# Gather of expert output rows by token: bounds-checked indirect DMA with a masked weight table

A Trainium2 kernel in raw Bass, reviewed for correctness before it was run.

## The reference

~~~python
import jax, jax.numpy as jnp
from jax import lax
import numpy as np
D_MODEL = 1024
BATCH = 1
SEQ = 128
DEPTH = 1
DEC_BATCH = 1
DEC_SEQ = 256
PAST_LEN = 128
GRID_W = 64
D_MIX = D_MODEL
D_RNN = D_MIX // 2
D_FOURIER = D_MIX - D_RNN
RNN_HEADS = 8
RNN_HEAD_DIM = D_RNN // RNN_HEADS
CONV_W = 4
CONV_LEFT = 2
RG_C = 8.0
FOURIER_GROUPS = 4
FOURIER_GROUP_DIM = D_FOURIER // FOURIER_GROUPS
D_IN = 2 * D_RNN + D_FOURIER
N_GROUPS = 4
EXPERTS_PER_GROUP = 4
N_EXPERTS = N_GROUPS * EXPERTS_PER_GROUP
TOP_K = 2
D_EXPERT = D_MODEL // 2
ALPHA = (2.0 * DEPTH) ** 0.25
BETA = (8.0 * DEPTH) ** -0.25
LN_EPS = 1e-5
N_MOD = 6
kernel_name = "hybrid_rglru_fnet_hmoe_flow_step"
def layer_norm(x, g, b):
    xf = x.astype(jnp.float32)
    mu = jnp.mean(xf, axis=-1, keepdims=True)
    var = jnp.mean(jnp.square(xf - mu), axis=-1, keepdims=True)
    y = (xf - mu) * lax.rsqrt(var + LN_EPS)
    return (y * g.astype(jnp.float32) + b.astype(jnp.float32)).astype(x.dtype)
def pos_embed_2d(n, d, dtype):
    rows = n // GRID_W
    r = jnp.repeat(jnp.arange(rows, dtype=jnp.float32), GRID_W)
    col = jnp.tile(jnp.arange(GRID_W, dtype=jnp.float32), rows)
    q = d // 4
    freqs = 1.0 / (10000.0 ** (jnp.arange(q, dtype=jnp.float32) / q))
    ar = r[:, None] * freqs[None]
    ac = col[:, None] * freqs[None]
    emb = jnp.concatenate([jnp.sin(ar), jnp.cos(ar), jnp.sin(ac), jnp.cos(ac)], axis=-1)
    return emb.astype(dtype)
def centred_conv(x, w, b):
    n = x.shape[1]
    xp = jnp.pad(x, ((0, 0), (CONV_LEFT, CONV_W - 1 - CONV_LEFT), (0, 0)))
    out = xp[:, 0:n] * w[0]
    for k in range(1, CONV_W):
        out = out + xp[:, k:k + n] * w[k]
    return out + b
def block_diag(x, w, b):
    bsz, n, _ = x.shape
    xh = x.reshape(bsz, n, RNN_HEADS, RNN_HEAD_DIM)
    y = jnp.einsum('bnhi,hij->bnhj', xh, w).reshape(bsz, n, D_RNN)
    return y + b
def _lin_combine(left, right):
    a1, b1 = left
    a2, b2 = right
    return a1 * a2, a2 * b1 + b2
def rglru_scan(x, wa, ba, wi, bi, lam, h0, reverse):
    xf = x.astype(jnp.float32)
    r = jax.nn.sigmoid(block_diag(x, wa, ba).astype(jnp.float32))
    i = jax.nn.sigmoid(block_diag(x, wi, bi).astype(jnp.float32))
    log_a = -RG_C * r * jax.nn.softplus(-lam.astype(jnp.float32))
    a = jnp.exp(log_a)
    mult = jnp.sqrt(-jnp.expm1(2.0 * log_a))
    bt = mult * i * xf
    h0f = h0.astype(jnp.float32)
    if reverse:
        bt = bt.at[:, -1].add(a[:, -1] * h0f)
    else:
        bt = bt.at[:, 0].add(a[:, 0] * h0f)
    _, h = lax.associative_scan(_lin_combine, (a, bt), axis=1, reverse=reverse)
    final = h[:, 0] if reverse else h[:, -1]
    return h.astype(x.dtype), final.astype(x.dtype)
def rglru_bidir(x, wa, ba, wi, bi, lam, h0):
    hf, sf = rglru_scan(x, wa[0], ba[0], wi[0], bi[0], lam[0], h0[:, 0], False)
    hb, sb = rglru_scan(x, wa[1], ba[1], wi[1], bi[1], lam[1], h0[:, 1], True)
    return hf + hb, jnp.stack([sf, sb], axis=1)
def fourier_mix(x, w, b):
    bsz, n, _ = x.shape
    xg = x.reshape(bsz, n, FOURIER_GROUPS, FOURIER_GROUP_DIM).astype(jnp.float32)
    f = jnp.fft.fft2(xg, axes=(1, 3), norm='ortho').real.astype(x.dtype)
    y = jnp.einsum('bngi,gij->bngj', f, w).reshape(bsz, n, D_FOURIER)
    return y + b
def hier_moe(h, wg, bg, we, be, w_gate, w_up, w_down):
    bsz, n, d = h.shape
    t = h.reshape(bsz * n, d)
    ntok = t.shape[0]
    pg = jax.nn.softmax((t @ wg + bg).astype(jnp.float32), axis=-1)
    g = jnp.argmax(pg, axis=-1)
    p_top = jnp.take_along_axis(pg, g[:, None], axis=-1)
    le = (t @ we + be).astype(jnp.float32).reshape(ntok, N_GROUPS, EXPERTS_PER_GROUP)
    le_g = jnp.take_along_axis(le, g[:, None, None], axis=1)[:, 0]
    pe = jax.nn.softmax(le_g, axis=-1)
    v, idx = lax.top_k(pe, TOP_K)
    v = v / jnp.sum(v, axis=-1, keepdims=True)
    w_k = p_top * v
    eidx = g[:, None] * EXPERTS_PER_GROUP + idx
    comb = jnp.sum(jax.nn.one_hot(eidx, N_EXPERTS, dtype=jnp.float32) * w_k[..., None], axis=1)
    hg = jnp.einsum('td,edf->tef', t, w_gate)
    hu = jnp.einsum('td,edf->tef', t, w_up)
    hid = jax.nn.silu(hg) * hu * comb[..., None].astype(t.dtype)
    out = jnp.einsum('tef,efd->td', hid, w_down)
    return out.reshape(bsz, n, d)
def trunk_layer(x, mod, h0, p):
    sh1, sc1, g1, sh2, sc2, g2 = [mod[:, k, None, :] for k in range(N_MOD)]
    h = x * (1.0 + sc1) + sh1
    u = h @ p['w_in']
    xr = u[..., :D_RNN]
    gr = u[..., D_RNN:2 * D_RNN]
    xf = u[..., 2 * D_RNN:]
    xr = centred_conv(xr, p['conv_w'], p['conv_b'])
    yr, states = rglru_bidir(xr, p['rg_wa'], p['rg_ba'], p['rg_wi'], p['rg_bi'], p['rg_lam'], h0)
    yr = yr * jax.nn.gelu(gr)
    yf = fourier_mix(xf, p['fn_w'], p['fn_b'])
    mix = jnp.concatenate([yr, yf], axis=-1) @ p['w_out']
    x = layer_norm(ALPHA * x + g1 * mix, p['ln1_g'], p['ln1_b'])
    h2 = x * (1.0 + sc2) + sh2
    y2 = hier_moe(h2, p['router_g_w'], p['router_g_b'], p['router_e_w'], p['router_e_b'],
                  p['ex_w_gate'], p['ex_w_up'], p['ex_w_down'])
    x = layer_norm(ALPHA * x + g2 * y2, p['ln2_g'], p['ln2_b'])
    return x, states
def setup_inputs(seed: int = 0) -> dict:
    key = jax.random.key(seed)
    ks = jax.random.split(key, 40)
    f32 = jnp.float32
    def nrm(k, shape, s):
        return jax.random.normal(k, shape, f32) * s
    lam_u = jax.random.uniform(ks[13], (DEPTH, 2, D_RNN), f32, 0.9, 0.999)
    return {
        'x_prompt': nrm(ks[0], (BATCH, SEQ, D_MODEL), 1.0),
        'x_sample': nrm(ks[1], (DEC_BATCH, DEC_SEQ, D_MODEL), 1.0),
        'state_rglru': nrm(ks[2], (DEC_BATCH, DEPTH, 2, D_RNN), 0.5),
        'c': nrm(ks[3], (DEC_BATCH, D_MODEL), 1.0),
        'c_ctx': nrm(ks[4], (D_MODEL,), 1.0),
        'ln_in_g': 1.0 + nrm(ks[5], (D_MODEL,), 0.02),
        'ln_in_b': nrm(ks[6], (D_MODEL,), 0.02),
        'w_ada': nrm(ks[7], (DEPTH, D_MODEL, N_MOD * D_MODEL), 0.5 * D_MODEL ** -0.5),
        'b_ada': nrm(ks[8], (DEPTH, N_MOD * D_MODEL), 0.02),
        'w_in': nrm(ks[9], (DEPTH, D_MODEL, D_IN), D_MODEL ** -0.5),
        'conv_w': nrm(ks[10], (DEPTH, CONV_W, D_RNN), CONV_W ** -0.5),
        'conv_b': nrm(ks[11], (DEPTH, D_RNN), 0.02),
        'rg_wa': nrm(ks[12], (DEPTH, 2, RNN_HEADS, RNN_HEAD_DIM, RNN_HEAD_DIM), RNN_HEAD_DIM ** -0.5),
        'rg_ba': nrm(ks[14], (DEPTH, 2, D_RNN), 0.02),
        'rg_wi': nrm(ks[15], (DEPTH, 2, RNN_HEADS, RNN_HEAD_DIM, RNN_HEAD_DIM), RNN_HEAD_DIM ** -0.5),
        'rg_bi': nrm(ks[16], (DEPTH, 2, D_RNN), 0.02),
        'rg_lam': jnp.log(lam_u) - jnp.log1p(-lam_u),
        'fn_w': nrm(ks[17], (DEPTH, FOURIER_GROUPS, FOURIER_GROUP_DIM, FOURIER_GROUP_DIM), FOURIER_GROUP_DIM ** -0.5),
        'fn_b': nrm(ks[18], (DEPTH, D_FOURIER), 0.02),
        'w_out': nrm(ks[19], (DEPTH, D_MIX, D_MODEL), BETA * D_MIX ** -0.5),
        'ln1_g': 1.0 + nrm(ks[20], (DEPTH, D_MODEL), 0.02),
        'ln1_b': nrm(ks[21], (DEPTH, D_MODEL), 0.02),
        'router_g_w': nrm(ks[22], (DEPTH, D_MODEL, N_GROUPS), D_MODEL ** -0.5),
        'router_g_b': nrm(ks[23], (DEPTH, N_GROUPS), 0.01),
        'router_e_w': nrm(ks[24], (DEPTH, D_MODEL, N_EXPERTS), D_MODEL ** -0.5),
        'router_e_b': nrm(ks[25], (DEPTH, N_EXPERTS), 0.01),
        'ex_w_gate': nrm(ks[26], (DEPTH, N_EXPERTS, D_MODEL, D_EXPERT), D_MODEL ** -0.5),
        'ex_w_up': nrm(ks[27], (DEPTH, N_EXPERTS, D_MODEL, D_EXPERT), D_MODEL ** -0.5),
        'ex_w_down': nrm(ks[28], (DEPTH, N_EXPERTS, D_EXPERT, D_MODEL), BETA * D_EXPERT ** -0.5),
        'ln2_g': 1.0 + nrm(ks[29], (DEPTH, D_MODEL), 0.02),
        'ln2_b': nrm(ks[30], (DEPTH, D_MODEL), 0.02),
    }
def reference(x_prompt, x_sample, state_rglru, c, c_ctx, ln_in_g, ln_in_b, w_ada, b_ada, w_in,
              conv_w, conv_b, rg_wa, rg_ba, rg_wi, rg_bi, rg_lam, fn_w, fn_b, w_out, ln1_g, ln1_b,
              router_g_w, router_g_b, router_e_w, router_e_b, ex_w_gate, ex_w_up, ex_w_down,
              ln2_g, ln2_b):
    n_lat = x_sample.shape[1]
    xp = layer_norm(x_prompt, ln_in_g, ln_in_b)
    xs = layer_norm(x_sample + pos_embed_2d(n_lat, D_MODEL, x_sample.dtype)[None], ln_in_g, ln_in_b)
    silu_c = jax.nn.silu(c)
    silu_ctx = jax.nn.silu(c_ctx)[None]
    new_states = []
    for l in range(DEPTH):
        p = {
            'w_in': w_in[l], 'conv_w': conv_w[l], 'conv_b': conv_b[l],
            'rg_wa': rg_wa[l], 'rg_ba': rg_ba[l], 'rg_wi': rg_wi[l], 'rg_bi': rg_bi[l], 'rg_lam': rg_lam[l],
            'fn_w': fn_w[l], 'fn_b': fn_b[l], 'w_out': w_out[l], 'ln1_g': ln1_g[l], 'ln1_b': ln1_b[l],
            'router_g_w': router_g_w[l], 'router_g_b': router_g_b[l],
            'router_e_w': router_e_w[l], 'router_e_b': router_e_b[l],
            'ex_w_gate': ex_w_gate[l], 'ex_w_up': ex_w_up[l], 'ex_w_down': ex_w_down[l],
            'ln2_g': ln2_g[l], 'ln2_b': ln2_b[l],
        }
        mod_ctx = (silu_ctx @ w_ada[l] + b_ada[l]).reshape(1, N_MOD, D_MODEL)
        mod_lat = (silu_c @ w_ada[l] + b_ada[l]).reshape(-1, N_MOD, D_MODEL)
        h0_ctx = jnp.zeros((xp.shape[0], 2, D_RNN), xp.dtype)
        xp, st_ctx = trunk_layer(xp, mod_ctx, h0_ctx, p)
        new_states.append(st_ctx)
        xs, _ = trunk_layer(xs, mod_lat, state_rglru[:, l], p)
    new_state_rglru = jnp.stack(new_states, axis=1)
    return (xp, xs, new_state_rglru)
_drawn_inputs = setup_inputs
def setup_inputs(seed=0):
    import zlib
    import numpy as np
    out = dict(_drawn_inputs(seed))
    spreads = {}
    factors = {'state_rglru': 6.233,
     'rg_ba': 8.0,
     'rg_bi': 6.576,
     'fn_b': 25.2,
     'ln1_g': 2.905,
     'ln1_b': 2.694,
     'router_g_b': 21.77,
     'router_e_b': 41.8,
     'ln2_g': 8.628,
     'ln2_b': 8.138}
    for name, (base, spread) in spreads.items():
        noise = np.random.default_rng([zlib.crc32(name.encode()), seed]).standard_normal(out[name].shape)
        drawn = base * np.exp(spread * noise) if base else spread * noise
        out[name] = __import__('jax').numpy.asarray(drawn.astype(out[name].dtype))
    for name, factor in factors.items():
        out[name] = (out[name] * factor).astype(out[name].dtype)
    return out
~~~

## The kernel before

This version passed the check below.

Parts that the change does not touch are left out, as marked.

~~~python
from contextlib import ExitStack
import numpy as np
import concourse.bass as bass
from concourse import mybir
F32 = mybir.dt.float32
F32R = mybir.dt.float32r
BF16 = mybir.dt.bfloat16
I32 = mybir.dt.int32
ALU = mybir.AluOpType
ACT = mybir.ActivationFunctionType
AX = mybir.AxisListType
P = 128
D = 1024
KD = D // P
SEQ = 128
LAT = 256
TOK = SEQ + LAT
NT = TOK // P
DR = D // 2
CR = DR // P
FG = 4
NE = 16
NG = 4
EPG = NE // NG
FE = D // 2
KF = FE // P
GRID_W = 64
ALPHA = 2.0 ** 0.25
LN_EPS = 1e-5
W = SEQ + 3 + LAT + 1
TC = [0, SEQ + 3, SEQ + 3 + P]
SEG = [(0, SEQ), (SEQ + 3, LAT)]
SEGC = [(0, SEQ), (SEQ, LAT)]
XW = W + 3
UNIT = 4096
RING = 6
SLOTS = 7
NP1 = 17
HALF = P // 2
CAP = P
PASSES = TOK // CAP
NSLOT = 2 * TOK
HS = NSLOT // 2
XCOL = NSLOT + CAP
NU = 3 * NE
LAST = NE - 1
G2_AT = NE - 3
BY_ROWS = 7
EMPTY = NSLOT + CAP
C_ID = 0
C_COD16 = 128
C_COD4 = C_COD16 + 16
C_SUM = C_COD4 + 4
C_ROW = C_SUM + NG + NE
C_SEG = C_ROW + 4
C_IOTA = C_SEG + 3 * NE
NCONST = C_IOTA + NSLOT
F_CH, F_CTX, F_LAT = 0, 256, 512
F_TRI = F_LAT + 2 * 512
NDFT = F_TRI + 2 * P
A_C, A_CTX, A_BADA, A_LNG, A_LNB, A_CW, A_CB, A_L1G, A_L1B, NA = 0, 8, 16, 64, 72, 80, 96, 100, 108, 116
B_BA, B_BI, B_LAM, B_ST, B_FB, NB = 0, 8, 16, 24, 32, 36
SH1, SC1, G1, SH2, SC2, G2 = range(6)
def constants():
# ... lines 65 to 90 left out
    k = np.arange(GRID_W, dtype=np.float32)[:, None] * freqs[None]
    pos = np.concatenate([np.sin(k), np.cos(k)], axis=-1).astype(np.float32)
    return c, f, pos
def build(nc, t):
    ctx = ExitStack()
    with ctx:
        def sem(name):
            return ctx.enter_context(nc.semaphore(name))
# ... lines 99 to 101 left out
        RB = UNIT * 4
# ... lines 103 to 106 left out
        place = [o]
        def keep(name, shape, dt=F32):
            n = int(np.prod(shape[1:])) * (2 if dt == BF16 else 4)
            n = (n + 31) // 32 * 32
            place[0] += n
            return at(name, place[0] - n, shape, dt)
        cst0 = place[0]
        cst = keep("cst", [P, NCONST])
        tri_ones = keep("tri_ones", [P, 2, P], BF16)
        marks16 = keep("marks16", [P, NT, NE], BF16)
        before16 = keep("before16", [P, NT, NE], BF16)
        strow = at("strow", place[0], [P, P])
        mrow = keep("mrow", [P, 512])
        cond32 = keep("cond32", [P, KD, 38])
        mod0 = place[0]
        modT = keep("modT", [P, 6 * KD, 2])
        cols = keep("cols", [P, NA + NB])
        cond = keep("cond", [P, KD, 2])
        cmod = keep("cmod", [P, 2, KD, 2])
        bga = keep("bga", [P, 16])
        slotd = at("slotd", place[0], [P, 2, NT])
        ab = at("ab", place[0] + 32, [P, 2])
        spl = keep("spl", [P, 6, 8])
        stat = keep("stat", [P, NT, 16])
        selq = keep("selq", [P, 4], F32R)
        stin = keep("stin", [P, 16])
        small = keep("small", [P, 8])
        pw = keep("pw", [P, 2, NT])
        wk = keep("wk", [P, 2, NT])
        comb = keep("comb", [P, NT, NE])
        totoff = keep("totoff", [P, 2, NE])
        io = keep("io", [P, 1 + PASSES, NE])
        cnt = keep("cnt", [P, 1 + NE + PASSES * NE], I32)
        rowid = keep("rowid", [P, 2, NT], I32)
        wr = keep("wr", [P, KD, 32])
        rb = keep("rb", [P, NG + NE])
        lg = keep("lg", [P, NT, NG + NE])
        router0 = place[0]
        rt = keep("rt", [P, 8, NT, NE])
        oh5 = at("oh5", router0, [P, NT, NG + NE])
        mark5 = at("mark5", router0 + 256, [P, NT, NG + NE])
        top5 = at("top5", router0 + 512, [P, 2, NT, 5])
        stq = at("stq", place[0], [P, 24])
        rs = keep("rs", [P, 12, NT])
        seltmp = at("seltmp", router0, [P, TOK])
        A0 = place[0]
        bg1 = at("bg1", A0 + 10240, [P, D])
        g1p = at("g1p", A0 + 14336, [P, 2, 512], F32R)
        lgT = at("lgT", A0, [P, TOK])
        tmp2 = at("tmp2", A0 + 10240, [P, 2, D])
        h2T = at("h2T", A0 + 18432, [P, KD, TOK])
        h2H = at("h2H", A0 + 30720, [P, NT, D], F32R)
        h2L = at("h2L", A0 + 43008, [P, NT, D], F32R)
        B0 = A0 + 39296
        rows0 = A0 + 55680
        end = rows0 + 8 * D * 4
        assert end <= base + nc.sbuf_bytes_remaining
        sel = at("sel", A0, [P, NT, NSLOT], F32R)
        Prow = at("Prow", A0 + 9216, [P, 2, TOK])
        selA = at("selA", A0 + 26624, [P, 2, HS])
        xTa = at("xTa", A0 + 12288, [P, KD // 2, XCOL])
        xTb = at("xTb", rows0, [P, KD // 2, XCOL])
# ... lines 169 to 173 left out
        selT = [at("selT0", A0 + 40960, [P, TOK], F32R), at("selT1", A0 + 70016, [P, TOK], F32R)]
        y12 = at("y12", A0 + 43008, [P, NT, D])
        yh = at("yh", A0, [P, D], F32R)
        yl = at("yl", A0 + 4096, [P, D], F32R)
        part = [at("part0", A0, [P, D]), at("part1", A0 + 4096, [P, D])]
        stage0 = cst0 + (C_IOTA + P + 7) // 8 * 8 * 4
        stage = at("stage", stage0, [P, D])
        selt = at("selt", stage0 + D * 4, [P, NT, P])
        assert stage0 + (D + NT * P) * 4 <= mod0
# ... lines 183 to 195 left out
        Z = at("Z", o, [P, 2, NT, 2 * P]); o += 2 * NT * 2 * P * 4
# ... lines 197 to 214 left out
        PS = ctx.enter_context(nc.psum_tensor("PS", [P, 8, 512], F32))
# ... lines 216 to 241 left out
        slot_rows = nc.dram_tensor("slot_rows", (EMPTY + 16, D), F32).ap()
# ... lines 243 to 251 left out
        WIN_UNIT = [2, 5, 6]
        CONSUMED = [0, 1, 3, 4, 2, 7, 8, 5, 9, 10, 6, 13, 14, 11, 15, 16, 12]
        ISSUED = [0, 1, 2, 3, 4, 5, 6, 7, 9, 10, 8, 13, 14, 11, 15, 16, 12]
        WOUT_UNIT = [11, 15]
        PIECES = [[(0, 0, 512), (1, 512, 512)], [(2, 0, 512), (3, 512, 512)], [(4, 0, 512), (5, 512, 256), (1, 768, 256)]]
        def consumed(u):
            return CONSUMED.index(u) + 1
        GATE_WITHIN = {5: 1, 6: 3, 7: 4, 8: 6}
        GATE_AFTER = {4: 0, 5: 2, 7: 5, 8: 7}
        ADA = [(SH1, 0), (SC1, 0), (SH1, 1), (SC1, 1), (G1, 0), (G1, 1), (SH2, 0), (SH2, 1), (SC2, 0), (SC2, 1),
               (G2, 0), (G2, 1)]
        ADA_UNIT = [0, 1, 3, 4, 7, 8, 9, 10, 13, 14, 16, 12]
        GA, GB, GG1, GD, GE = range(5)
        MEMBERS = [(0, 1), (2, 3), (4, 5), (6, 7, 8, 9), (10, 11)]
        SUM_BANK = [6, 6, 6, 5, 1]
        COL_PS = [(7, 0), (7, 16), None, (4, 0), (0, 0)]
        COL_COUNT = {GA: 1, GB: 2, GD: 3, GE: 4}
# ... lines 269 to 279 left out
        BACK = [2, 6, 2]
# ... lines 281 to 311 left out
        REST = [(0, 1), (5, 6), (3, 4)]
# ... lines 313 to 331 left out
        def _(sp):
# ... lines 333 to 357 left out
            for v, e, j in [order[v] for v in (2, 3, RING, 0, 4, 5, 1)] + order[SLOTS:]:
# ... lines 359 to 367 left out
                if v == 1:
                    sp.dma_start(slot_rows[:, :], t["empty"].partition_broadcast(EMPTY + 16)).then_inc(s["empty_in"], 16)
            sp.wait_ge(s["unit_used"], NU - SLOTS + 1)
            for r, n in enumerate(("ln2_g", "ln2_b")):
# ... lines 372 to 374 left out
            def again(k, pb, e):
                sp.wait_ge(s["ov_acc"], k * NT + 1)
                for j in range(3):
                    w = experts[j][:, bass.ds(e, 1)]
                    sp.dma_start(expert_view(ring[j], j),
                                 w.rearrange("p a h c n -> p (a h) c n" if j == 2 else "p a k n -> p (a k) n"))\
                        .then_inc(s["ov_in"], 16)
            overflow(sp, most, again)
            for i in range(NT):
                dst = t["y_prompt"][0] if i == 0 else t["y_sample"][0, (i - 1) * P:i * P]
                for n, (c0, w_) in enumerate(((0, D),) if i < NT - 1 else ((0, 512), (512, 512))):
                    sp.wait_ge(s["fin_done"], i + n + 1)
                    sp.dma_start(dst[:, c0:c0 + w_], y12[:, i, c0:c0 + w_]).then_inc(s["out_done"], 16)
            sp.wait_ge(s["out_done"], 16 * (NT + 1))
        @block.scalar
        def _(act):
# ... lines 391 to 455 left out
            def gelu_tanh(c):
                act.wait_ge(s["gelu_t"], c + 1)
                act.activation(xpad[:, c, 0:W], xpad[:, c, 0:W], ACT.Tanh, scale=float(np.sqrt(2 / np.pi)))\
                    .then_inc(s["gelu_th"], 1)
            def fourier_out(g):
# ... lines 461 to 565 left out
            def rows_out(e):
# ... lines 567 to 580 left out
                def many():
# ... lines 582 to 584 left out
                    for h in range(2):
                        act.dma_start(slot_rows[bass.ds(off, CAP), 512 * h:512 * (h + 1)],
                                      dst[:, 512 * h:512 * (h + 1)]).then_inc(s["row_out"], 16)
                fork(act, counts[e], few, many)
            def x_in(e):
# ... lines 590 to 598 left out
                def few():
                    act.copy(dst[:, 0:KD // 2, 0:HALF], xTa[:, :, bass.ds(off, HALF)])
                    act.copy(dst[:, KD // 2:, 0:HALF], xTb[:, :, bass.ds(off, HALF)]).then_inc(s["xs_ready"], 1)
                def many():
                    act.copy(dst[:, 0:KD // 2, :], xTa[:, :, bass.ds(off, CAP)])
                    act.copy(dst[:, KD // 2:, :], xTb[:, :, bass.ds(off, CAP)]).then_inc(s["xs_ready"], 1)
                fork(act, n, few, many)
            def gate_tanh(e):
# ... lines 607 to 658 left out
            def again(k, pb, e):
                off = act.value_load(cnt[0:1, bass.ds(pb * NE + e + 1 + NE, 1)], min_val=0, max_val=NSLOT)
                act.wait_ge(s["ov_acc"], k * NT + 1)
                act.copy(xs[0][:, 0:KD // 2, :], xTa[:, :, bass.ds(off, CAP)])
                act.copy(xs[0][:, KD // 2:, :], xTb[:, :, bass.ds(off, CAP)]).then_inc(s["ov_xs"], 1)
                act.wait_ge(s["ov_g"], k + 1)
                act.activation(sg[:, :], PS[:, 0, :], ACT.Tanh, scale=0.5).then_inc(s["ov_sg"], 1)
# ... lines 666 to 673 left out
        def _(dve):
            n_step = [0]
            n_norm = [0]
            def step(ins):
                n_step[0] += 1
                ins.then_inc(s["dve_step"], 1)
            def link(ins):
                step(ins)
                dve.wait_ge(s["dve_step"], n_step[0])
            def norm_var(x, st):
                step(dve.bn_stats(st[:, 0:6], x[:, 0:512]))
                link(dve.bn_stats(st[:, 6:12], x[:, 512:1024]))
                link(dve.bn_aggr(st[:, 12:14], st[:, 0:12].rearrange("p (a b) -> p a b", b=6)))
# ... lines 687 to 703 left out
            for i in range(NT):
                dve.wait_ge(x_in[i], 16)
                if i > 0:
                    x = xn[:, i, :]
                    dve.wait_ge(pos_in[0], 32)
                    dve.wait_ge(pos_in[i], 32)
                    step(dve.tensor_tensor(x[:, D // 2:], x[:, D // 2:], pos[:, 0, :], ALU.add))
                    link(dve.tensor_tensor(x[:, 0:D // 2], x[:, 0:D // 2], pos[:, i, :], ALU.add))
                norm_var(xn[:, i, :], stat[:, i, :])
# ... lines 713 to 786 left out
            for b in range(2):
# ... lines 788 to 797 left out
                for it in range(4 * b, 4 * b + 4):
                    c, d = it // 2, it % 2
                    for n, (c0, m) in enumerate(SEG):
# ... lines 801 to 805 left out
                        if n == 0:
                            step(sc_)
                    sc_.then_inc(s["scan_done"], 1)
                    dve.wait_ge(s["scan_done"], it + 1)
# ... lines 810 to 817 left out
            dve.wait_ge(s["mrow_sb"], GG1 + 1)
            step(dve.tensor_copy(selq[:, :], cst[:, C_SUM:C_SUM + 4]))
            link(dve.tensor_copy(g1p[:, 0, :], mrow[:, :]))
            dve.tensor_tensor(g1p[:, 1, :], mrow[:, :], g1p[:, 0, :].bitcast(F32), ALU.subtract).then_inc(s["g1p_done"], 1)
            dve.wait_ge(s["lnin_in"], 32)
            for i in range(NT):
                link(dve.tensor_tensor(xn[:, i, :], xn[:, i, :], lnin[:, 0, :], ALU.mult))
                step(dve.tensor_tensor(xn[:, i, :], xn[:, i, :], lnin[:, 1, :], ALU.add))
            dve.wait_ge(s["dve_step"], n_step[0])
            dve.wait_ge(s["p1_used"], consumed(WIN_UNIT[2]))
            for c in range(CR):
                dve.wait_ge(s["gelu_done"], c + 1)
                for (c0, m), (k0, _) in zip(SEG, SEGC):
                    step(dve.scalar_tensor_tensor(out=mixT[:, c, k0:k0 + m], in0=xc[:, c, c0:c0 + m],
                                                  scalar=0.5, in1=gr[:, c, c0:c0 + m], op0=ALU.mult, op1=ALU.mult))
                dve.wait_ge(s["dve_step"], n_step[0])
                dve.nop().then_inc(s["yr_done"], 1)
            dve.wait_ge(s["bg1_in"], 16)
            for q in range(2):
                dve.wait_ge(s["row_ps"], q + 1)
                b0 = 2 + 4 * q
                step(dve.tensor_tensor(rows[:, q, :], PS[:, b0:b0 + 2, :].rearrange("p a n -> p (a n)"), bg1[:, :], ALU.add))
                dve.wait_ge(s["dve_step"], n_step[0])
                dve.nop().then_inc(s["row_sb"], 1)
# ... lines 842 to 914 left out
            og, first = oh5[:, :, 0:NG], oh5[:, :, NG:]
            oh1, oh2, pair, asg = rt[:, 4], rt[:, 5], rt[:, 6], marks16[:, :, :]
            mx2, top = rs[:, 0:4, :].rearrange("p a i -> p i a"), rs[:, 4:8, :].rearrange("p a i -> p i a")
            link(dve.scalar_tensor_tensor(out=rt[:, 7], in0=first, scalar=-2e30, in1=el, op0=ALU.mult, op1=ALU.add))
            first_max(by_group(rt[:, 7]), C_COD4, by_group(oh2), mx2, by_group(rt[:, 4]), top)
            og4 = og.unsqueeze(3).broadcast_to([P, NT, NG, EPG])
            link(dve.tensor_tensor(pair, first, oh2, ALU.add))
            dve.tensor_tensor(by_group(asg), by_group(pair), og4, ALU.mult).then_inc(s["assign_done"], 1)
            link(dve.tensor_tensor(by_group(pair), by_group(pair), og4, ALU.mult))
            link(dve.tensor_tensor_scan(rt[:, 7].rearrange("p i e -> p (i e)"), cst[:, C_SEG:C_SEG + NT * NE],
                                        pair.rearrange("p i e -> p (i e)"), 0.0, ALU.mult, ALU.add))
            dve.tensor_tensor(before16[:, :, :], rt[:, 7], pair, ALU.subtract).then_inc(s["assign_done"], 1)
            step(dve.tensor_tensor(by_group(oh1), by_group(first), og4, ALU.mult))
            step(dve.tensor_tensor(by_group(oh2), by_group(oh2), og4, ALU.mult))
            low_part(1)
            dve.wait_ge(s["rank_ps"], 1)
            place_ps = PS[:, 0, 0:NT * NE].rearrange("p (i e) -> p i e", e=NE)
            dve.wait_ge(s["dve_step"], n_step[0])
            step(dve.tensor_tensor(rt[:, 7], place_ps, oh1, ALU.mult))
            step(dve.tensor_tensor(rt[:, 6], place_ps, oh2, ALU.mult))
            step(dve.tensor_copy(totoff[:, :, :], PS[:, 0, NT * NE:(NT + 2) * NE].rearrange("p (a e) -> p a e", e=NE)))
            dve.wait_ge(s["dve_step"], n_step[0] - 1)
            step(dve.tensor_reduce(pw[:, 0, :], rt[:, 7], AX.X, ALU.add))
            step(dve.tensor_reduce(pw[:, 1, :], rt[:, 6], AX.X, ALU.add))
            dve.wait_ge(s["dve_step"], n_step[0])
            dve.nop().then_inc(s["pw_done"], 1)
            def pick(m):
                h, i = m // NT, m % NT
                need(dve, "sel_done", m - 1)
                dve.tensor_scalar(selA[:, m % 2, :], cst[:, C_IOTA + h * HS:C_IOTA + (h + 1) * HS], pw[:, 0, i:i + 1],
                                  None, ALU.is_equal).then_inc(s["selA_done"], 1)
            def pick2(m):
                h, i = m // NT, m % NT
                dve.wait_ge(s["selA_done"], m + 1)
                dve.scalar_tensor_tensor(out=sel[:, i, h * HS:(h + 1) * HS], in0=cst[:, C_IOTA + h * HS:C_IOTA + (h + 1) * HS],
                                         scalar=pw[:, 1, i:i + 1], in1=selA[:, m % 2, :], op0=ALU.is_equal, op1=ALU.add)\
                    .then_inc(s["sel_done"], 1)
            dve.wait_ge(s["iota_in"], 16)
            dve.wait_ge(s["h2b_ps"], NT)
            for m in range(2 * NT):
                if m == 2:
                    low_part(2)
                pick(m)
                pick2(m)
            tot, off = totoff[:, 0, :], totoff[:, 1, :]
            link(dve.tensor_reduce(small[:, 0:1], tot, AX.X, ALU.max))
            step(dve.tensor_copy(cnt[:, 0:1], small[:, 0:1]))
            step(dve.tensor_copy(cnt[:, 1:1 + NE], tot))
            for pb in range(PASSES):
                step(dve.tensor_scalar(cnt[:, 1 + NE + pb * NE:1 + NE + (pb + 1) * NE], off, float(pb * CAP),
                                       float(NSLOT), ALU.add, ALU.min))
            dve.wait_ge(s["dve_step"], n_step[0])
            dve.nop().then_inc(s["route_done"], 1)
            for q in range(1 + PASSES):
                row = cst[:, C_ROW + q:C_ROW + q + 1]
                link(dve.tensor_scalar(io[:, q, :], off, row, 1.0, ALU.add, ALU.add))
                link(dve.scalar_tensor_tensor(out=io[:, q, :], in0=tot, scalar=row, in1=io[:, q, :], op0=ALU.is_gt,
                                              op1=ALU.mult))
                dve.tensor_scalar(io[:, q, :], io[:, q, :], -1.0, None, ALU.add).then_inc(s["io_done"], 1)
            far, inv = rs[:, 4:6, :], rs[:, 6:8, :]
            for j, oh in enumerate((oh1, oh2)):
                link(dve.tensor_tensor(rt[:, 6], oh, off.unsqueeze(1).broadcast_to([P, NT, NE]), ALU.mult))
                link(dve.tensor_reduce(far[:, j, :], rt[:, 6], AX.X, ALU.add))
            link(dve.tensor_tensor(far, pw[:, :, :], far, ALU.subtract))
            link(dve.tensor_scalar(far, far, float(CAP), None, ALU.is_ge))
            link(dve.tensor_scalar(inv, pw[:, :, :], totoff[:, 1, BY_ROWS:BY_ROWS + 1], None, ALU.is_ge))
            link(dve.tensor_tensor(inv, inv, far, ALU.max))
            link(dve.tensor_scalar(far, pw[:, :, :], -1.0, float(EMPTY), ALU.mult, ALU.add))
            link(dve.tensor_tensor(inv, inv, far, ALU.mult))
            dve.tensor_tensor(rowid[:, :, :], pw[:, :, :], inv, ALU.add).then_inc(s["rowid_done"], 1)
            gaps, over, gap = mark5[:, :, 0:NG], mark5[:, :, NG:2 * NG], rs[:, 8, :]
            step(dve.tensor_tensor(over, gl, wide(mx0, NG), ALU.subtract))
            link(dve.tensor_tensor(gaps, mx2, mx1, ALU.subtract))
            link(dve.tensor_tensor(gaps, gaps, og, ALU.mult))
            link(dve.tensor_reduce(gap, gaps, AX.X, ALU.add))
            dve.nop().then_inc(s["gap_done"], 1)
            dve.wait_ge(s["st_ps"], 1)
            mod_out(GE)
            dve.tensor_copy(strow[0:8, :], PS[0:8, 1, 0:P]).then_inc(s["st_row"], 1)
            dve.wait_ge(s["pos_pool"], 2)
            total, ratio = rs[:, 10, :], rs[:, 9, :]
            link(dve.tensor_reduce(total, mark5[:, :, 2 * NG:3 * NG], AX.X, ALU.add))
            link(dve.tensor_scalar(rs[:, 11, :], ratio, 1.0, None, ALU.add))
            link(dve.tensor_tensor(total, total, rs[:, 11, :], ALU.mult))
            link(dve.reciprocal(wk[:, 0, :], total))
            link(dve.tensor_tensor(wk[:, 1, :], wk[:, 0, :], ratio, ALU.mult))
            step(dve.tensor_tensor(rt[:, 6], oh1, wide(wk[:, 0, :], NE), ALU.mult))
            link(dve.tensor_tensor(rt[:, 7], oh2, wide(wk[:, 1, :], NE), ALU.mult))
            dve.tensor_tensor(comb[:, :, :], rt[:, 6], rt[:, 7], ALU.add).then_inc(s["comb_done"], 1)
            counts = {}
            def silu(e):
                if e < LAST:
                    counts[e] = tokens_of(dve, e)
                dve.wait_ge(s["sg_done"], e + 1)
                fork(dve, counts[e],
                     lambda: dve.scalar_tensor_tensor(out=sg[:, 0:FE // 2], in0=sg[:, 0:FE // 2], scalar=1.0,
                                                      in1=PS[:, gate_bank(e), 0:FE // 2], op0=ALU.add, op1=ALU.mult)
                     .then_inc(s["silu_done"], 1),
                     lambda: dve.scalar_tensor_tensor(out=sg[:, :], in0=sg[:, :], scalar=1.0, in1=PS[:, gate_bank(e), :],
                                                      op0=ALU.add, op1=ALU.mult).then_inc(s["silu_done"], 1))
            def hid_part(bank, h):
                cs = slice(h * (FE // 2), (h + 1) * (FE // 2))
                return dve.scalar_tensor_tensor(out=hid[:, cs].rearrange("p (c q) -> p q c", c=2),
                                                in0=sg[:, cs].rearrange("p (q c) -> p q c", c=2), scalar=0.5,
                                                in1=PS[:, bank, cs].rearrange("p (q c) -> p q c", c=2),
                                                op0=ALU.mult, op1=ALU.mult)
            def hidden(e):
                used(dve, unit(e, 1))
                dve.wait_ge(s["silu_done"], e + 1)
                need(dve, "ht_ps", e)
                fork(dve, counts[e], lambda: hid_part(up_bank(e), 0).then_inc(s["hid_done"], 1),
                     lambda: (hid_part(up_bank(e), 0), hid_part(up_bank(e), 1).then_inc(s["hid_done"], 1)))
            def choose(e):
                if e == BY_ROWS:
                    dve.wait_ge(s["io_done"], 1 + PASSES)
                    dve.wait_ge(s["prow_sb"], 1)
                    dve.wait_ge(s["comb_done"], 1)
                    dve.wait_ge(s["disp_sb"], 2 * KD)
                n = e - BY_ROWS
                need(dve, "selT_done", n)
                need(dve, "c_ps", NT * (n - 1))
                def rows_of(q):
                    dve.tensor_scalar(seltmp[:, :], Prow[:, 0, :], io[:, q, e:e + 1], None, ALU.is_equal)\
                        .then_inc(s["selA2"], 1)
                    dve.wait_ge(s["selA2"], n + 1)
                    dve.scalar_tensor_tensor(out=selT[e % 2][:, :], in0=Prow[:, 1, :], scalar=io[:, q, e:e + 1],
                                             in1=seltmp[:, :], op0=ALU.is_equal, op1=ALU.add).then_inc(s["selT_done"], 1)
                fork(dve, counts[e], lambda: rows_of(0), lambda: rows_of(1))
            def y_low(e):
                dve.wait_ge(s["yh_done"], e - BY_ROWS + 1)
                high, low = y_parts(e)
                fork(dve, counts[e],
                     lambda: dve.tensor_tensor(low[:, 0:512], PS[:, 3, :], high[:, 0:512].bitcast(F32), ALU.subtract)
                     .then_inc(s["yl_done"], 1),
                     lambda: dve.tensor_tensor(low[:, :], PS[:, 3:5, :].rearrange("p a n -> p (a n)"),
                                               high[:, :].bitcast(F32), ALU.subtract).then_inc(s["yl_done"], 1))
            def add_rows(e):
                k = e - 1 - BY_ROWS
                i, j = k // 2, k % 2
                dve.wait_ge(s["got_in"], 16 * (k + 1))
                dve.wait_ge(s["acc_done"], NT * k + i + 1)
                dve.scalar_tensor_tensor(out=y12[:, i, :], in0=stage[:, :], scalar=wk[:, j, i:i + 1], in1=y12[:, i, :],
                                         op0=ALU.mult, op1=ALU.add).then_inc(s["sum_done"], 1)
            def gather(e, i):
                n = e - BY_ROWS
                dve.wait_ge(s["c_ps"], NT * n + i + 1)
                src, y = both(c_banks(e, i)), halves(y12[:, i, :])
                if n == 0:
                    dve.tensor_scalar(y, src, comb[:, i, e:e + 1], None, ALU.mult).then_inc(s["acc_done"], 1)
                else:
                    dve.wait_ge(s["acc_done"], NT * (n - 1) + i + 1)
                    need(dve, "sum_done", min(n, 2 * NT))
                    dve.scalar_tensor_tensor(out=y, in0=src, scalar=comb[:, i, e:e + 1], in1=y,
                                             op0=ALU.mult, op1=ALU.add).then_inc(s["acc_done"], 1)
            def settle(i):
                m = y12[:, i, :]
                dve.wait_ge(s["acc_done"], NT * (LAST - 1 - BY_ROWS) + i + 1)
                dve.wait_ge(s["sum_done"], 2 * NT)
                link(dve.tensor_tensor(m, m, g2r[:, 1, :], ALU.mult))
                dve.scalar_tensor_tensor(out=m, in0=xn[:, i, :], scalar=ALPHA, in1=m, op0=ALU.mult, op1=ALU.add)\
                    .then_inc(s["settle_done"], 1)
            def slot_marks():
                dve.wait_ge(s["st_out"], 16)
                dve.wait_ge(s["modT_ps"], COL_COUNT[GE])
                link(dve.tensor_scalar(slotd[:, :, :], pw[:, :, :], totoff[:, 1, LAST:], None, ALU.subtract))
                number = cst[:, C_IOTA:C_IOTA + P]
                for i in range(NT):
                    link(dve.tensor_scalar(selt[:, i, :], number, slotd[:, 0, i:i + 1], None, ALU.is_equal))
                    dve.scalar_tensor_tensor(out=selt[:, i, :], in0=number, scalar=slotd[:, 1, i:i + 1], in1=selt[:, i, :],
# ... lines 1084 to 1148 left out
            def from_ps():
                dve.wait_ge(s["c_ps"], NT * (NE - BY_ROWS))
                for i in range(NT):
                    dve.tensor_copy(halves(y12[:, i, :]), both(REST[i])).then_inc(s["ov_back"], 1)
                dve.wait_ge(s["ov_back"], NT)
                dve.nop().then_inc(s["ov_acc"], 1)
            def to_ps():
                for i in range(NT):
                    dve.tensor_copy(both(REST[i]), halves(y12[:, i, :])).then_inc(s["ov_back"], 1)
                dve.wait_ge(s["ov_back"], 2 * NT)
            def again(k, pb, e):
# ... lines 1160 to 1165 left out
                hid_part(1, 1).then_inc(s["ov_hid"], 1)
                row = io[:, bass.ds(pb + 1, 1), bass.ds(e, 1)].rearrange("p a b -> p (a b)")
                dve.tensor_scalar(seltmp[:, :], Prow[:, 0, :], row, None, ALU.is_equal).then_inc(s["ov_selA"], 1)
                dve.wait_ge(s["ov_selA"], k + 1)
# ... lines 1170 to 1174 left out
                for i in range(NT):
                    dve.wait_ge(s["ov_c"], k * NT + i + 1)
                    dve.wait_ge(s["ov_acc"], k * NT + i + 1)
                    dve.scalar_tensor_tensor(out=gsum[:, :], in0=PS[:, 5:7, :].rearrange("p a n -> p (a n)"),
                                             scalar=comb[:, i, bass.ds(e, 1)], in1=g2r[:, 1 if i else 0, :],
                                             op0=ALU.mult, op1=ALU.mult).then_inc(s["ov_part"], 1)
                    dve.wait_ge(s["ov_part"], k * NT + i + 1)
                    dve.tensor_tensor(y12[:, i, :], y12[:, i, :], gsum[:, :], ALU.add).then_inc(s["ov_acc"], 1)
                dve.wait_ge(s["ov_acc"], k * NT + NT + 1)
            overflow(dve, most, again, from_ps, to_ps)
            def rest_var(i):
                st = stat[:, i, :]
                dve.wait_ge(s["c_ps"], NT * (LAST - BY_ROWS) + i + 1)
                step(dve.bn_stats(st[:, 0:6], PS[:, REST[i][0], :]))
                link(dve.bn_stats(st[:, 6:12], PS[:, REST[i][1], :]))
                link(dve.bn_aggr(st[:, 12:14], st[:, 0:12].rearrange("p (a b) -> p a b", b=6)))
                dve.tensor_scalar(st[:, 13:14], st[:, 13:14], LN_EPS, None, ALU.add).then_inc(s["var_done"], 1)
            def spread(i):
                st, m = stat[:, i, :], y12[:, i, :]
                if i == 0:
                    dve.wait_ge(s["ln2_in"], 32)
                step(dve.scalar_tensor_tensor(out=halves(m), in0=both(REST[i]), scalar=st[:, 12:13], in1=halves(ln2[:, 0, :]),
                                              op0=ALU.subtract, op1=ALU.mult))
                norm_root(st)
# ... lines 1199 to 1208 left out
        def _(pool):
# ... lines 1210 to 1233 left out
                link(pool.tensor_scalar(tg, tg, 0.044715, 1.0, ALU.mult, ALU.add))
                pool.tensor_tensor(tg, tg, g, ALU.mult).then_inc(s["gelu_t"], 1)
                pool.wait_ge(s["gelu_th"], c + 1)
                link(pool.tensor_scalar(tg, tg, 1.0, None, ALU.add))
                pool.tensor_tensor(g, g, tg, ALU.mult).then_inc(s["gelu_done"], 1)
            pool.dma_start(wr[:, :, 0:NG], t["router_g_w"][0].rearrange("(k p) n -> p k n", p=P)).then_inc(s["rtr_in"], 16)
            pool.dma_start(wr[:, :, NG:NG + NE], t["router_e_w"][0].rearrange("(k p) n -> p k n", p=P)).then_inc(s["rtr_in"], 16)
            pool.dma_start(rb[:, 0:NG], t["router_g_b"].partition_broadcast(P)).then_inc(s["rtr_in"], 16)
            pool.dma_start(rb[:, NG:], t["router_e_b"].partition_broadcast(P)).then_inc(s["rtr_in"], 16)
            pool.wait_ge(s["ln1_in"], 32)
            for i in range(NT - 1):
                pool.wait_ge(s["xh_ps"], 2 * i + 2)
                link(pool.tensor_tensor(xn[:, i, :], xn[:, i, :], rows[:, 2, :], ALU.mult))
                pool.tensor_tensor(xn[:, i, :], xn[:, i, :], rows[:, 3, :], ALU.add).then_inc(s["x1_done"], 1)
            pool.wait_ge(s["sel_done"], 2 * NT)
            pool.wait_ge(s["x1_done"], NT)
            pool.memset(xTa[:, :, NSLOT:], 0.0)
            pool.memset(xTb[:, :, NSLOT:], 0.0).then_inc(s["tail0"], 1)
            pool.wait_ge(s["st_row"], 1)
            pool.dma_start(t["new_state"], strow[0:2 * CR, :]).then_inc(s["st_out"], 16)
            pool.wait_ge(s["st_out"], 16)
            link(pool.tensor_scalar(xn[:, 0, :], xn[:, 0, :], ALPHA, None, ALU.mult))
            pool.wait_ge(s["rowid_done"], 1)
            pool.wait_ge(s["row_out"], 32 * BY_ROWS)
            for k in range(2 * NT):
                need(pool, "sum_done", k)
                pool.indirect_dma_start(stage[:, :], None, slot_rows,
                                        bass.IndirectOffsetOnAxis(ap=rowid[:, k % 2, k // 2:k // 2 + 1], axis=0))\
                    .then_inc(s["got_in"], 16)
            pool.wait_ge(s["g2_sb"], 4)
            pool.wait_ge(s["acc_done"], NT * (LAST - 1 - BY_ROWS) + 1)
            link(pool.tensor_tensor(y12[:, 0, :], y12[:, 0, :], g2r[:, 0, :], ALU.mult))
            pool.tensor_tensor(y12[:, 0, :], y12[:, 0, :], xn[:, 0, :], ALU.add).then_inc(s["pool_settled"], 1)
        @block.tensor
        def _(pe):
            ident = cst[:, C_ID:C_ID + P]
            pe.wait_ge(s["const_in"], 16)
            pe.wait_ge(s["rowA_in"], 16)
            pe.transpose(PS[:, 7, 0:NA], rowA[0:NA, :], cst[0:NA, C_ID:C_ID + NA])
            pe.wait_ge(s["rowB_in"], 16)
            pe.transpose(PS[:, 7, NA:NA + NB], rowB[0:NB, :], cst[0:NB, C_ID:C_ID + NB]).then_inc(s["cols_ps"], 1)
            def ada_sums(n, ks=range(KD)):
                g = next(i for i, m in enumerate(MEMBERS) if n in m)
                m = n - MEMBERS[g][0]
                last = n == MEMBERS[g][-1]
                u = ADA_UNIT[n]
                if u in half_in:
                    pe.wait_ge(half_in[u], 16)
                else:
                    p1_loaded(pe, u)
                w = unit3(ring[(ADA_UNIT[n] + 1) % RING])
                if m == 0 and ks[0] == 0:
                    if g == GB:
                        pe.wait_ge(s["mrow_sb"], 1)
                    elif g == GG1:
# ... lines 1289 to 1494 left out
            for i in range(NT + 2):
# ... lines 1496 to 1499 left out
                if i < NT:
                    for j in range(NT):
                        mm = pe.matmul(PS[:, 0, NE * i:NE * (i + 1)], tri_ones[:, 1, :], before16[:, j, :],
                                       start=False, stop=(j == NT - 1))
            mm.then_inc(s["rank_ps"], 1)
            ada_sums(11, range(KD // 2, KD))
# ... lines 1506 to 1521 left out
            for q in range(2):
                for i in range(NT):
                    mm = pe.matmul(PS[:, q, i * P:(i + 1) * P], pw[:, q, i:i + 1].broadcast_to([P, P]), ident,
                                   start=True, stop=True)
            mm.then_inc(s["prow_ps"], 1)
# ... lines 1527 to 1636 left out
            def combine_last(i):
# ... lines 1638 to 1641 left out
                def few():
                    for h in range(2):
                        mm = pe.matmul(PS[:, REST[i][h], :], m[HALF * h:HALF * (h + 1), :], gz[HALF * h:HALF * (h + 1), 0:512],
                                       start=False, stop=True)
                    mm.then_inc(s["c_ps"], 1)
                def many():
                    for h in range(2):
                        mm = pe.matmul(PS[:, REST[i][h], :], m, gz[:, h * 512:(h + 1) * 512], start=False, stop=True)
                    mm.then_inc(s["c_ps"], 1)
                fork(pe, counts[LAST], few, many)
            def rest(i):
# ... lines 1653 to 1658 left out
                for h in range(2):
                    pe.matmul(PS[:, REST[i][h], :], ident, y12[:, i, 512 * h:512 * (h + 1)], start=True, stop=False)
            def slot_weights():
                counts[LAST] = tokens_of(pe, LAST)
# ... lines 1663 to 1750 left out
_INS = ["x_prompt", "x_sample", "w_ada", "w_in", "rg_wa", "rg_wi", "fn_w", "w_out", "router_g_w", "router_e_w",
        "router_g_b", "router_e_b", "ex_w_gate", "ex_w_up", "ex_w_down", "ln1_g", "ln1_b", "ln2_g", "ln2_b"]
_COLS_A = ["c", "c_ctx", "b_ada", "ln_in_g", "ln_in_b", "conv_w", "conv_b", "ln1_g", "ln1_b"]
_COLS_B = ["rg_ba", "rg_bi", "rg_lam", "state_rglru", "fn_b"]
def kernel(**inputs):
# ... lines 1756 to 1768 left out
    t = {n: nc.dram_tensor("in_" + n, a.shape, mybir.dt.from_np(a.dtype), kind="ExternalInput").ap()
         for n, a in arrays.items()}
    outs = {"y_prompt": (1, SEQ, D), "y_sample": (1, LAT, D), "new_state": (8, P)}
    for n, shape in outs.items():
        t[n] = nc.dram_tensor("out_" + n, shape, F32, kind="ExternalOutput").ap()
# ... lines 1774 to 1777 left out
~~~

## The change

Expert output rows for experts below `BY_ROWS` are gathered per token from `slot_rows` into `stage` and added to `y12` with the routing weight. Tokens whose choice is not served this way used to fetch an empty row at index `EMPTY`. The change lets the indirect DMA skip those tokens through `bounds_check=EMPTY - 1, oob_is_err=False`. A new table `wrow`, equal to `wk` times a 0/1 validity mask, cancels whatever `stage` holds in a skipped row.

~~~diff
--- before.py
+++ after.py
@@ -137,8 +137,9 @@
         totoff = keep("totoff", [P, 2, NE])
         io = keep("io", [P, 1 + PASSES, NE])
         cnt = keep("cnt", [P, 1 + NE + PASSES * NE], I32)
         rowid = keep("rowid", [P, 2, NT], I32)
+        wrow = keep("wrow", [P, 2, NT])
         wr = keep("wr", [P, KD, 32])
         rb = keep("rb", [P, NG + NE])
         lg = keep("lg", [P, NT, NG + NE])
         router0 = place[0]
@@ -978,10 +979,12 @@
             link(dve.tensor_tensor(far, pw[:, :, :], far, ALU.subtract))
             link(dve.tensor_scalar(far, far, float(CAP), None, ALU.is_ge))
             link(dve.tensor_scalar(inv, pw[:, :, :], totoff[:, 1, BY_ROWS:BY_ROWS + 1], None, ALU.is_ge))
             link(dve.tensor_tensor(inv, inv, far, ALU.max))
-            link(dve.tensor_scalar(far, pw[:, :, :], -1.0, float(EMPTY), ALU.mult, ALU.add))
-            link(dve.tensor_tensor(inv, inv, far, ALU.mult))
+            way = rt[:, 6, 0, 0:2 * NT].rearrange("p (j i) -> p j i", j=2)
+            link(dve.tensor_scalar(way, pw[:, :, :], -1.0, float(EMPTY), ALU.mult, ALU.add))
+            link(dve.tensor_scalar(far, inv, -1.0, 1.0, ALU.mult, ALU.add))
+            link(dve.tensor_tensor(inv, inv, way, ALU.mult))
             dve.tensor_tensor(rowid[:, :, :], pw[:, :, :], inv, ALU.add).then_inc(s["rowid_done"], 1)
             gaps, over, gap = mark5[:, :, 0:NG], mark5[:, :, NG:2 * NG], rs[:, 8, :]
             step(dve.tensor_tensor(over, gl, wide(mx0, NG), ALU.subtract))
             link(dve.tensor_tensor(gaps, mx2, mx1, ALU.subtract))
@@ -997,8 +1000,9 @@
             link(dve.tensor_scalar(rs[:, 11, :], ratio, 1.0, None, ALU.add))
             link(dve.tensor_tensor(total, total, rs[:, 11, :], ALU.mult))
             link(dve.reciprocal(wk[:, 0, :], total))
             link(dve.tensor_tensor(wk[:, 1, :], wk[:, 0, :], ratio, ALU.mult))
+            step(dve.tensor_tensor(wrow[:, :, :], wk[:, :, :], far, ALU.mult))
             step(dve.tensor_tensor(rt[:, 6], oh1, wide(wk[:, 0, :], NE), ALU.mult))
             link(dve.tensor_tensor(rt[:, 7], oh2, wide(wk[:, 1, :], NE), ALU.mult))
             dve.tensor_tensor(comb[:, :, :], rt[:, 6], rt[:, 7], ALU.add).then_inc(s["comb_done"], 1)
             counts = {}
@@ -1052,9 +1056,9 @@
                 k = e - 1 - BY_ROWS
                 i, j = k // 2, k % 2
                 dve.wait_ge(s["got_in"], 16 * (k + 1))
                 dve.wait_ge(s["acc_done"], NT * k + i + 1)
-                dve.scalar_tensor_tensor(out=y12[:, i, :], in0=stage[:, :], scalar=wk[:, j, i:i + 1], in1=y12[:, i, :],
+                dve.scalar_tensor_tensor(out=y12[:, i, :], in0=stage[:, :], scalar=wrow[:, j, i:i + 1], in1=y12[:, i, :],
                                          op0=ALU.mult, op1=ALU.add).then_inc(s["sum_done"], 1)
             def gather(e, i):
                 n = e - BY_ROWS
                 dve.wait_ge(s["c_ps"], NT * n + i + 1)
@@ -1257,9 +1261,10 @@
             pool.wait_ge(s["row_out"], 32 * BY_ROWS)
             for k in range(2 * NT):
                 need(pool, "sum_done", k)
                 pool.indirect_dma_start(stage[:, :], None, slot_rows,
-                                        bass.IndirectOffsetOnAxis(ap=rowid[:, k % 2, k // 2:k // 2 + 1], axis=0))\
+                                        bass.IndirectOffsetOnAxis(ap=rowid[:, k % 2, k // 2:k // 2 + 1], axis=0),
+                                        bounds_check=EMPTY - 1, oob_is_err=False)\
                     .then_inc(s["got_in"], 16)
             pool.wait_ge(s["g2_sb"], 4)
             pool.wait_ge(s["acc_done"], NT * (LAST - 1 - BY_ROWS) + 1)
             link(pool.tensor_tensor(y12[:, 0, :], y12[:, 0, :], g2r[:, 0, :], ALU.mult))
~~~

## The check

The check is the build for the chip, then a run in the instruction-level simulator with its race detector on. The run must end, and the outputs must be finite and agree with the reference within bounds. The ways it can end:

A. it passes
B. a data race: two accesses to the same memory (SBUF, PSUM or DRAM) that nothing orders, a PSUM bank conflict among them
C. a semaphore race: a wait that different increments can meet, or an increment or clear that is not ordered with a wait and can change what the wait sees
D. deadlock or hang: instructions wait on each other for ever, whether the build finds the cycle, the simulator stops, or the run times out
E. NaN or inf turns up in an output or on the way
F. wrong values: finite, but they differ from the reference by more than the check allows
G. a read of memory that was never written or still holds another tile's data, or an access out of bounds
H. the build refuses the kernel: no space, an operand or instruction that the hardware rules do not allow, or a check of the builder such as low-precision accumulation
I. the chip stops the program with an error

## The review, before the run

**Mask and row ids.** `inv` is 1 where `pw >= off[BY_ROWS]` or where the slot is at least `CAP` past its expert's start. `way` is `EMPTY - pw`, `far` becomes `1 - inv`, and `rowid = pw + inv*way`. An invalid token gets 896 and the bound is 895, so it is skipped. Valid ids stay below 768. Each of these instructions but the `rowid` one is a `link`, so DVE read-after-write is ordered. Safe.

**Scratch.** `way` lies in `rt[:, 6]`, bytes 1152 to 1344 of the router area, past `oh5`, `mark5` and `top5`. Its last reader is linked before `rt[:, 6]` is rewritten for `comb`. `far` (`rs[:, 4:6]`) must now survive until `wrow`. The DVE code shown in between writes only `rs` 8, 10 and 11, and `ratio` is `rs[9]`. `stq` aliases `rs[0:8]`, but no visible line writes it here. Probably safe.

**`wrow` ordering.** It is a `step`; the following `link` waits for the full `dve_step` count, which includes it. `add_rows` comes later on the same engine. Shapes are all [P, 2, NT]. Safe.

**Semaphores.** There are still six gathers, each adding 16 to `got_in`. `add_rows` waits for `16 * (k + 1)`. The next gather waits for `sum_done` k before reusing `stage`. These counts are unchanged.

**Space.** `wrow` takes 32 bytes and moves A0 by 32. The visible `keep` tiles total about 13.8 KB, six ring slots 98 KB, and the region from A0 to `end` 88.4 KB. With an assumed 12 KB for `xn`, this comes close to the roughly 208 KiB the Trainium skill's SBUF page gives as usable, but appears to fit.

**Contents of `stage` before the first gather.** This place deserves the least trust. Previously every partition received a full row in every gather, so prior contents were irrelevant. Now a skipped partition keeps them, and `add_rows` still computes `stage * wrow + y12`. A zero weight cancels only finite data, and no visible line clears `stage`.

`stage` overlays older tiles:
- C_IOTA = 128 + 16 + 4 + 20 + 4 + 48 = 220, so NCONST = 988.
- `stage0 = cst0 + (C_IOTA + P + 7) // 8 * 8 * 4` is `cst0 + 1408`, and `stage` ends at `cst0 + 5504`.
- `cst` data ends at 988 * 4 = 3952, but `keep` rounds to 32 bytes, so `tri_ones` starts at 3968.

Most inherited bytes are finite: iota numbers, bf16 ones and marks read as fp32, and `mrow`, which is read whole for `g1p`. The 16 bytes from 3952 to 3968 belong to no kept tile. They are columns 636 to 639 of `stage`, and no visible instruction writes them before the first gather. The simulator holds NaN there.

At k = 0 (tile 0, first choice), every token whose first expert is 7 or higher is skipped. With 16 experts that is roughly half of 128 partitions. For each, 0 * NaN + y12 is NaN in four columns of `y12[:, 0, :]`. Layer norm then spreads it through the whole row of `y_prompt`. Tiles 1 and 2 suffer too on partitions not yet filled by a valid gather.

This is closed only if a hidden line clears `stage`, or an earlier alias covers the padding. The separate `iota_in` load leaves room for such an alias, but nothing shown proves one. The cause is an unwritten read; the expected symptom is a NaN at the first `add_rows`.

**Numerics otherwise.** Stale gathered rows are finite and multiplied by exact zero, and valid tokens keep the same weights.

Chances: A 22%, B 4%, C 1%, D 1%, E 50%, F 4%, G 14%, H 3%, I 1%.

Forecast: E

## The result

The version produced NaN or inf.

~~~text
NonfiniteError: stage_117 has 340 nan elements, 0.2593994140625%
~~~

## The repair

A later version passed the same check. Against the failing version:

~~~diff
--- before.py
+++ after.py
@@ -1253,18 +1253,20 @@
             pool.wait_ge(s["x1_done"], NT)
             pool.memset(xTa[:, :, NSLOT:], 0.0)
             pool.memset(xTb[:, :, NSLOT:], 0.0).then_inc(s["tail0"], 1)
             pool.wait_ge(s["st_row"], 1)
             pool.dma_start(t["new_state"], strow[0:2 * CR, :]).then_inc(s["st_out"], 16)
             pool.wait_ge(s["st_out"], 16)
             link(pool.tensor_scalar(xn[:, 0, :], xn[:, 0, :], ALPHA, None, ALU.mult))
             pool.wait_ge(s["rowid_done"], 1)
             pool.wait_ge(s["row_out"], 32 * BY_ROWS)
+            pool.wait_ge(s["modT_ps"], COL_COUNT[GE])
+            link(pool.memset(stage[:, :], 0.0))
             for k in range(2 * NT):
                 need(pool, "sum_done", k)
                 pool.indirect_dma_start(stage[:, :], None, slot_rows,
                                         bass.IndirectOffsetOnAxis(ap=rowid[:, k % 2, k // 2:k // 2 + 1], axis=0),
                                         bounds_check=EMPTY - 1, oob_is_err=False)\
                     .then_inc(s["got_in"], 16)
             pool.wait_ge(s["g2_sb"], 4)
             pool.wait_ge(s["acc_done"], NT * (LAST - 1 - BY_ROWS) + 1)
             link(pool.tensor_tensor(y12[:, 0, :], y12[:, 0, :], g2r[:, 0, :], ALU.mult))
~~~

## Why

**The lines at fault.** The change adds `bounds_check=EMPTY - 1, oob_is_err=False` to the gather into `stage`. `EMPTY` is `NSLOT + CAP`, which is 768 + 128 = 896, so the bound is 895. For a token not served by rows, `inv` is 1, `way` is 896 - `pw`, and `rowid` is `pw + way` = 896. That is past the bound, so the DMA writes nothing to that partition.

Before the change, index 896 was a real row, because `slot_rows` has `EMPTY + 16` rows and all are filled from `t["empty"]`. Every gather therefore wrote every partition of `stage`. After the change a skipped partition keeps what was there, and `add_rows` still reads all of `stage[:, :]`. The factor `wrow` is 0 there, but 0 times NaN is NaN.

**Where the NaN comes from.** `stage` is laid over older tiles.
- `C_IOTA` is 220, so `stage0` is `cst0 + 352 * 4`, or `cst0 + 1408`, and `stage` ends at `cst0 + 5504`.
- `NCONST` is 220 + 768 = 988, so the data of `cst` ends at byte 3952. `keep` rounds up to 32 bytes, so `tri_ones` starts at 3968.
- The 16 bytes between belong to no kept tile. They are four fp32 columns of `stage`, 636 to 639. The simulator holds NaN in memory never written.

**The count.** The message says "stage_117 has 340 nan elements, 0.2593994140625%". `stage` has 128 * 1024 = 131072 elements, and 340 of 131072 is that percentage. 340 is 4 * 85, which is four columns on 85 partitions. On this reading, 85 of the 128 partitions had not been written by a gather. The message reports no NaN in the rest of `stage`.

If the check looks at what an instruction reads, the reader is `add_rows` at k = 0: the NaNs are there only if the first gather skipped partitions, and the first read would already find them. The message names no instruction, so the trip is inferred.

**The repair.** `link(pool.memset(stage[:, :], 0.0))` removes the fault. It writes all 4096 bytes of every partition, the gap included, before the first gather. A skipped partition then holds 0.0 or a row from an earlier gather, and both give 0 when multiplied by `wrow`. This cures the cause, since the result no longer depends on old memory. It relies on gathered rows being finite. `link` presumably makes Pool wait for the memset before it issues the gather; the Pool definition is among the omitted lines.

`pool.wait_ge(s["modT_ps"], COL_COUNT[GE])` does not remove the NaN. It appears to order the clearing after the last use of the overlaid `mrow`, though the lines that raise `modT_ps` are omitted: `mrow` starts at `cst0 + 4672`, so its first 832 bytes lie in `stage`, and `slot_marks` takes the same wait before writing `selt`, which also overlays `mrow`. Whether the memset alone would have raced is not run.

The `way`, `far` and `wrow` arithmetic is unchanged by the repair and is not at fault. `wrow` is still needed, because a skipped partition can hold a stale real row.

**Not settled.** No run shows which columns and partitions were NaN. An omitted line could alias the gap, but the exact multiple of four agrees with nothing having written it. Clearing only those four columns should also satisfy the check; that is not run.

## On a chip

The dependence on old SBUF contents would exist on a chip too: a skipped partition would multiply whatever lies in the 16-byte gap by zero, which is harmless for finite bits and gives NaN for a NaN or infinity pattern. This rests on the code and on floating-point arithmetic; nothing shown says what those bytes hold on a chip.

## The review in hindsight

The review named the cause and the right letter. The deciding step was to ask what a skipped partition keeps ("Now a skipped partition keeps them") and then to lay `stage` over the older tiles byte by byte, instead of accepting the zero in `wrow` as enough. That found "The 16 bytes from 3952 to 3968", or columns 636 to 639. The run's 340 is 4 * 85, which agrees with four columns.

One estimate was looser. It put the skipped share at "roughly half of 128 partitions", while the count points to 85. It also followed the NaN through layer norm into `y_prompt`, a path the run does not show, because the tool's message names `stage` itself. The review's separate forecast of "a NaN at the first `add_rows`" is the closer one. Its caution that a hidden alias might cover the padding was fair for the lines it could see.

## What to carry to other kernels

When a DMA that wrote every row becomes one that may skip rows, check what the destination holds in a skipped row before the first transfer. A zero weight cancels only finite data, so check that the buffer is cleared, and that rows left by earlier transfers are finite. For a buffer laid over older tiles, work out the overlay in bytes and include the padding between tiles, because rounding can leave bytes that nothing ever writes.
